# A change to a kernel

A Trainium2 kernel in Tile for eight cores. Each change is traced through the code before it is run; then its result is given, and at the end why.

## The inputs

From the reference program:

~~~python
D_MODEL = 1024
BATCH = 1
SEQ = 512
DEPTH = 1
HEAD_DIM = 64
RWKV_HEADS = 12
RWKV_WIDTH = RWKV_HEADS * HEAD_DIM
DECAY_LORA = 64
ICLR_LORA = 64
GATE_LORA = 128
ATTN_GROUPS = ((128, 1), (512, 4), (2048, 16))
HEADS_PER_GROUP = 4
ATTN_HEADS = HEADS_PER_GROUP * len(ATTN_GROUPS)
ATTN_WIDTH = ATTN_HEADS * HEAD_DIM
ATTN_OUT_WIDTH = HEADS_PER_GROUP * HEAD_DIM
ATTN_BLOCK = 128
ROPE_THETA = 10000.0
D_FF = -(-8 * D_MODEL // (3 * 256)) * 256
SHIFT_WIDTH = 3 * RWKV_WIDTH + DECAY_LORA + ICLR_LORA + GATE_LORA
IN_WIDTH = SHIFT_WIDTH + 3 * ATTN_WIDTH + 2 * D_MODEL
NORM_EPS = 1e-6
GN_EPS = 64e-5
kernel_name = "hybrid_rwkv7_dilated_attn_gated_block"
_drawn_inputs = setup_float32
def setup_float32(seed: int = 0) -> dict:
    key = jax.random.key(0)
    ks = iter(jax.random.split(key, 32))
    f32 = jnp.float32
    nrm = lambda shape, sc: jax.random.normal(next(ks), shape, f32) * sc
    L, D, RW = DEPTH, D_MODEL, RWKV_WIDTH
    return {
        "x": nrm((BATCH, SEQ, D), 1.0),
        "c": nrm((BATCH, D), 1.0),
        "w_ada": nrm((L, D, 6 * D), 0.5 * D ** -0.5),
        "b_ada": nrm((L, 6 * D), 0.02),
        "g_pre_mix": 1.0 + nrm((L, D), 0.05),
        "g_post_mix": 1.0 + nrm((L, D), 0.05),
        "w_in": nrm((L, D, IN_WIDTH), D ** -0.5),
        "mu_shift": jax.random.uniform(next(ks), (L, SHIFT_WIDTH), f32, 0.0, 1.0),
        "w0": jax.random.uniform(next(ks), (L, RW), f32, -5.0, -0.5),
        "w2": nrm((L, DECAY_LORA, RW), 0.1 * DECAY_LORA ** -0.5),
        "a0": nrm((L, RW), 0.5),
        "a2": nrm((L, ICLR_LORA, RW), 0.5 * ICLR_LORA ** -0.5),
        "g2": nrm((L, GATE_LORA, RW), GATE_LORA ** -0.5),
        "k_k": 0.85 + nrm((L, RW), 0.05),
        "k_a": 1.0 + nrm((L, RW), 0.05),
        "r_k": nrm((L, RWKV_HEADS, HEAD_DIM), 0.1),
        "lnx_w": 1.0 + nrm((L, RW), 0.05),
        "lnx_b": nrm((L, RW), 0.02),
        "w_a": nrm((L, RW, D), RW ** -0.5),
        "w_b": nrm((L, ATTN_OUT_WIDTH, D), ATTN_OUT_WIDTH ** -0.5),
        "w_out": nrm((L, D, D), D ** -0.5),
        "g_pre_ffn": 1.0 + nrm((L, D), 0.05),
        "g_post_ffn": 1.0 + nrm((L, D), 0.05),
        "w_ffn_in": nrm((L, D, 2 * D_FF), D ** -0.5),
        "w_ffn_out": nrm((L, D_FF, D), D_FF ** -0.5),
    }
def setup_float32(seed=0):
    import zlib
    import numpy as np
    out = dict(_drawn_inputs(seed))
    spreads = {}
    factors = {'g_post_mix': 3.384,
     'w2': 8.0,
     'k_k': 3.272,
     'k_a': 2.807,
     'lnx_w': 4.983,
     'lnx_b': 8.0,
     'g_pre_ffn': 2.806,
     'g_post_ffn': 4.11}
    for name, (base, spread) in spreads.items():
        noise = np.random.default_rng([zlib.crc32(name.encode()), seed]).standard_normal(out[name].shape)
        drawn = base * np.exp(spread * noise) if base else spread * noise
        out[name] = __import__('jax').numpy.asarray(drawn.astype(out[name].dtype))
    for name, factor in factors.items():
        out[name] = (out[name] * factor).astype(out[name].dtype)
    return out
def setup_inputs():
    return {k: jnp.asarray(v).astype(jnp.bfloat16) for k, v in setup_float32(0).items()}
~~~

## The kernel

This version passes the check below. Parts that the changes do not touch are left out, as marked.

~~~python
import numpy as np
import ml_dtypes
from concourse import mybir
import concourse.bass as bass
import concourse.tile as tile
AF = mybir.ActivationFunctionType
OP = mybir.AluOpType
BF = mybir.dt.bfloat16
F32 = mybir.dt.float32
U16 = mybir.dt.uint16
GROUPS = [list(range(8))]
LN2 = 0.6931471805599453
def input_shard_spec():
    return {}
def _consts():
    p = np.arange(128)[:, None]
    q = np.arange(128)[None, :]
    ident = (p == q).astype(np.float32)
    ones2 = (p // 64 == q // 64).astype(np.float32)
    pair = (p % 64 == q % 64).astype(np.float32)
    i2 = (p % 64 == np.arange(64)[None, :]).astype(np.float32)
    c64 = np.arange(64)[None, :]
# ... lines 23 to 28 left out
    def rope(t):
        ang = t[..., None] * inv
        c, s = np.cos(ang), np.sin(ang)
        return np.concatenate([c, c], -1), np.concatenate([-s, s], -1)
# ... lines 33 to 36 left out
    NEG = -1e30
# ... lines 38 to 42 left out
        to = 4 * m[:, None] + 2 * np.arange(2)[None, :] + par
# ... lines 44 to 50 left out
def kernel(tc, ins, outs, dbg=None):
# ... lines 52 to 66 left out
    with ExitStack() as es:
# ... lines 68 to 71 left out
        def swap_ps(name, bufs):
            if psx[0] is not None:
                psx[0].__exit__(None, None, None)
            psx[0] = tc.psum_pool(name=name, bufs=bufs)
            ps[0] = psx[0].__enter__()
        TAGS = dict(h2a0="hTo", fa0="xn", rcv0="xt", rcv1="wao", fa1="wae", h2a1="xn", zg="lnn", part="hT", wf="wr", x1="P", prod="tw",
                    wo0="xt", wo1="xn", w2f="ada2", wb="ada1", h2n="sq", h2T="rn", mT="na", YTr="fk", yl0="yl0", su0="enP", su1="ta", su2="tg",
                    fo="kkn", jkz="jk", jkx="jk", jkf="jk", junk2="junk")
        def T(shape, dt, name, bufs=1):
            tag = TAGS.get(name, name)
            if name[:2] in ("Qn", "Sn"):
                tag, bufs = name[:3], 2
            if name[:3] == "tmp":
                tag, bufs = "tmp", 2
            if tag in ("junk", "jk"):
                bufs = 2
            return sb.tile(shape, dt, name=name, tag=tag, bufs=bufs)
        def PS(name):
            return ps[0].tile([128, 512], F32, name=name, tag="bank")
        def PW(name):
            return ps[0].tile([128, 2, 512], F32, name=name, tag="wide")
        def PA(name):
            return pa.tile([128, 512], F32, name=name, tag="abank")
# ... lines 95 to 100 left out
        ada1 = T([128, 8, 256], BF, "ada1")
        rows = lambda n: ins[n][0].rearrange("(k p) -> k p", p=128)
        ca = T([128, 960], BF, "ca")
        prA = T([56, 128], BF, "prA")
# ... lines 105 to 116 left out
        def loads2():
# ... lines 118 to 121 left out
            nc.sync.dma_start(prB[3:5, :], mus[2304:2560].rearrange("(k p) -> k p", p=128))
            sl = lambda n: ins[n][0][bass.ds(off, 128)].unsqueeze(0)
            nc.sync.dma_start(prB[5:6, :], sl("w0"))
            nc.sync.dma_start(prB[6:7, :], sl("a0"))
# ... lines 126 to 132 left out
            nc.sync.dma_start(wr[:, :, 256:384], w_in[:, :, bass.ds(off + 1536, 128)])
        ident = ca[:, 0:128]
        ones2 = ca[:, 128:256]
        ones64 = ca[:, 256:384]
# ... lines 137 to 141 left out
        cent = ca[:, 832:960]
        b4 = lambda a: a.unsqueeze(1).broadcast_to([128, 4, 64])
        def ag(o, i, rep=None, rear=None):
            with tc.collective(replica_groups=GROUPS, shared_outs=[o], sems=1) as cc:
                (r,) = cc.sems
                inc = cc.remote_dma_broadcast_einops(o, i, remote_sem=r, repeat=rep, rearrange=rear)
                cc.wait_inc(r, inc, acquire=[o])
        cn = T([128, 16], F32, "cn")
        nc.vector.memset(cn[:, 0:8], -0.5)
# ... lines 151 to 157 left out
        nc.vector.tensor_mul(cT[:], ct[:], crow[:])
        pw0 = PA("warm0")
        for q in range(5):
            lastw = nc.tensor.matmul(pw0[:], xt[:, 0, 0:128], xt[:, 0, 0:512], start=True, stop=True)
        pm = PA("pm")
        for i in range(2):
            for k in range(8):
                with tc.issue_after(lastw.ins):
                    lastpm = nc.tensor.matmul(pm[:, i:i + 1], ada1[:, k, 128 * i:128 * i + 128], cT[:, k:k + 1], start=k == 0, stop=k == 7)
        nc.vector.tensor_copy(sm[:], pm[:, 0:2])
        pw0 = PA("warm1")
        with tc.issue_after(lastpm.ins):
            for q in range(11):
# ... lines 171 to 214 left out
        WO = []
        def loads3():
            for n in range(2):
                w_ = T([128, 4, 1024], BF, "wo%d" % n)
                WO.append(w_)
                for q in range(2):
                    nc.sync.dma_start(w_[:, 2 * q:2 * q + 2, :], wov[n][:, 2 * q:2 * q + 2, :])
        def loads4():
            w2f = T([128, 3, 1024], BF, "w2f")
            nc.gpsimd.tensor_copy(w2f[:, 0:3, 0:1], OTr[:, 7, 0:3].unsqueeze(2))
            nc.sync.dma_start(w2f[:, 0, :], wfo[bass.ds(pid * 352, 128), :])
            nc.sync.dma_start(w2f[:, 1, :], wfo[bass.ds(pid * 352 + 128, 128), :])
            nc.sync.dma_start(w2f[0:96, 2, :], wfo[bass.ds(pid * 352 + 256, 96), :])
            return w2f
# ... lines 229 to 233 left out
        for k2_ in range(4):
            pt = PS("pt")
            ptb.append(pt[:].bitcast(BF))
        for g in range(2):
            for i in (2 * g, 2 * g + 1):
# ... lines 239 to 246 left out
            for i in (2 * g, 2 * g + 1):
                lastxn = nc.vector.tensor_scalar_mul(xn[:, i, :], xt[:, i, :], rstd[:, i:i + 1])
                for k in range(8):
                    nc.tensor.transpose(ptb[k // 2][:, 512 * (k % 2) + 128 * i:512 * (k % 2) + 128 * i + 128], xn[:, i, 128 * k:128 * k + 128], ident)
        ppA = PA("ppA")
        ppAb = ppA[:].bitcast(BF)
        nc.tensor.transpose(ppAb[:, 0:56], prA[:], ident[0:56, 0:56])
        prT = T([128, 56], F32, "prT")
        with tc.issue_after(lastxn.ins):
# ... lines 256 to 263 left out
        for k2_ in range(4):
            for kk in range(2):
                k = 2 * k2_ + kk
                src = ptb[k2_][:, 512 * kk:512 * kk + 512]
                if k2_ % 2 == 0 or k == 7:
                    lasthT = nc.vector.tensor_scalar(hT[:, k, :], src, gs[:, k:k + 1], sh[:, k:k + 1], OP.mult, OP.add)
                else:
                    act(hT[:, k, :], src, AF.Identity, scale=gs[:, k:k + 1], bias=sh[:, k:k + 1])
        if dbg:
            dbg(nc, "hT", hT)
        loads3()
        ET = mybir.EngineType
        mid = ExitStack()
        mid.enter_context(tc.manual_schedule(engines={ET.PE, ET.DVE, ET.Activation}))
        ck = lambda i: slice(128 * i, 128 * i + 128)
        HS = [slice(0, 64), slice(64, 128)]
        lo_, hi_ = HS
        c4 = lambda a: a.rearrange("p (c t) -> p c t", t=128)
        c6 = lambda a: a.rearrange("p (c t) -> p c t", t=64)
        mm = nc.tensor.matmul
        ve = nc.vector
        def proj_mm(s, pj=None, ks=range(8)):
            pj = pj or PS("pj")
            for q, k in enumerate(ks):
                mm(pj[:], wr[:, k, 128 * s:128 * s + 128], hT[:, k, :], start=q == 0, stop=q == 7)
            return pj
        def proj_ev(s, pj):
            tmp = T([128, 514], BF, "tmp%d" % s)
            nc.gpsimd.memset(tmp[:, 0:1], 0.0)
            act(tmp[:, 1:513], pj[:], AF.Copy, scale=C(s))
            o = T([128, 512], BF, "shf%d" % s)
            ve.scalar_tensor_tensor(o[:], pj[:], omm[:, s:s + 1], tmp[:, 0:512], OP.mult, OP.add)
            return o
        pj3 = proj_mm(3, ks=(0, 2, 1, 4, 3, 5, 6, 7))
        ppB = PA("ppB")
        ppBb = ppB[:].bitcast(BF)
        nc.tensor.transpose(ppBb[:, 0:12], prB[:], ident[0:12, 0:12])
        prU = T([128, 12], F32, "prU")
        prV = T([128, 24], F32, "prV")
        nc.vector.tensor_copy(prU[:], ppBb[:, 0:12])
        C = lambda r: prU[:, r:r + 1]
# ... lines 305 to 313 left out
        pj1 = proj_mm(1)
        pgl = PA("pgl")
        for k in range(8):
            mm(pgl[:, 0:64], wr[:, k, 512:640], hT[:, k, bass.ds(pidt * 64, 64)], start=k == 0, stop=k == 7)
# ... lines 318 to 321 left out
        ag(pg8[:], lgs[:], rep="R p t -> S p R t")
        pwm = PA("pwm")
        mm(pwm[:], wl[0:64, :], lo[0:64, :], start=True, stop=True)
        pam = PA("pam")
        mm(pam[:], wl[64:128, :], lo[64:128, :], start=True, stop=True)
        tw = T([128, 512], F32, "tw")
# ... lines 328 to 330 left out
        P = T([128, 512], F32, "P")
# ... lines 332 to 341 left out
        pj0 = proj_mm(0)
        pn = PA("pn")
        mm(pn[:], ones2, sq[:], start=True, stop=True)
        pj2 = proj_mm(2)
# ... lines 346 to 352 left out
        WC = T([128, 4], F32, "WC")
# ... lines 354 to 360 left out
        ve.tensor_mul(k2[:], fk[:], kT[:])
        ka = T([128, 512], BF, "ka")
        nc.gpsimd.tensor_tensor(ka[:], k2[:], enP[:], OP.mult)
        ve.tensor_mul(na[:], na[:], enP[:])
        ve.tensor_mul(na[:], na[:], kk0[:])
        AR = T([128, 4, 2, 128], BF, "AR")
# ... lines 367 to 382 left out
        for h in range(2):
# ... lines 384 to 386 left out
            nc.gpsimd.tensor_scalar(n1[:], b4(i2), -1.0, 0.0, OP.mult, OP.add)
            S0.append(s0_); N1.append(n1)
            OFF.append(T([64, 4, 64], BF, "off%d" % h))
        hTo = T([128, 8, 2, 128], BF, "hTo")
        hv = hT[:].rearrange("p k (m jr r) -> p k jr m r", jr=2, r=2)
        for jr in range(2):
            nc.gpsimd.tensor_copy(hTo[:, :, jr, :], hv[:, :, jr, :, bass.ds(parp, 1)].rearrange("p k m o -> p k (m o)"))
        QK = [T([128, 448], BF, "qk%d" % jr) for jr in range(2)]
        kv0 = T([128, 4, 128], BF, "kv0")
        gsend = T([128, 4, 256], BF, "gsend")
        POS, PST = {}, {}
        hr = lambda k, i: hT[:, k, :].rearrange("p (m i) -> p i m", i=4)[:, i]
        def own(jr, ks):
            if jr not in POS:
                POS[jr] = PA("po")
            for k in ks:
                mm(POS[jr][:, 0:448], hTo[:, k, jr, :], won[:, k, :], start=k == 0, stop=k == 7)
        def own_ev(jr):
            act(QK[jr][:], POS[jr][:, 0:448], AF.Copy)
            rope_q(jr)
        def kv(i):
            if "kv" not in PST:
                PST["kv"] = PA("pkv")
            for k in range(8):
                mm(PST["kv"][:, ck(i)], hr(k, i), wst[:, k, 0:128], start=k == 0, stop=k == 7)
        def kv_ev():
            act(kv0[:], c4(PST["kv"][:]), AF.Copy)
            rope_k()
        def gate(i, ks=range(8)):
            g_ = i // 2
            if g_ not in PST:
                PST[g_] = PA("pst")
            for k in ks:
                mm(PST[g_][:, 256 * (i % 2):256 * (i % 2) + 256], hr(k, i), wst[:, k, 128:384], start=k == 0, stop=k == 7)
        def gate_ev(g_):
            sl_ = slice(2 * g_, 2 * g_ + 2)
            act(gsend[:, sl_, :], PST[g_][:].rearrange("p (i f) -> p i f", f=256), AF.Tanh, scale=0.5)
            nc.gpsimd.tensor_scalar(gsend[:, sl_, :], gsend[:, sl_, :], 0.5, 0.5, OP.mult, OP.add)
        TOK, PTK = {}, {}
        def tok(n):
            src, rhs = {"Vtk": (lambda i: vT[:, ck(i)], cent), "Atk": (lambda i: AR[:, i, 0, :], ident),
                        "Ktk": (lambda i: ka[:, ck(i)], ident), "Btk": (lambda i: bn[:, ck(i)], ident)}[n]
            pt = PTK[n] = PA("ptk")
            for q in range({"Ktk": 2}.get(n, 0)):
                mm(pt[:], ident, ka[:], start=True, stop=True)
            for i in range(4):
                if n == "Vtk":
                    mm(pt[:, ck(i)], src(i), rhs, start=True, stop=True)
                else:
                    nc.tensor.transpose(pt[:].bitcast(BF)[:, ck(i)], src(i), rhs)
        def tok_ev(n):
            o = TOK[n] = T([128, 4, 128], BF, n)
            if n == "Vtk":
                act(o[:], c4(PTK[n][:]), AF.Copy)
            else:
                ve.tensor_copy(o[:], c4(PTK[n][:].bitcast(BF)[:, 0:512]))
        def warm(rhs, n, pool=PA):
            pw_ = pool("warm")
            for q in range(n):
                mm(pw_[:], ident, rhs, start=True, stop=True)
        SC, PSC = {}, {}
        def scores(nme):
            lt, a = {"B0": (ka, 0), "B1": (ka, 1), "A1": (bn, 1)}[nme]
            pb_ = PSC[nme] = [PA("psc") for h in range(2)]
            for i in range(4):
                for h in range(2):
                    mm(pb_[h][:, ck(i)], lt[HS[h], ck(i)], AR[HS[h], i, a, :], start=True, stop=True)
        def scores_ev(nme):
            for h in range(2):
                m = T([128, 4, 128], BF, "%s%d" % (nme, h))
                if h == 0 or nme == "B1":
                    act(m[:], c4(PSC[nme][h][:]), AF.Copy)
                else:
                    ve.tensor_copy(m[:], c4(PSC[nme][h][:]))
                nc.gpsimd.affine_select(m[:], m[:], pattern=[[0, 4], [1, 128]], compare_op=OP.is_gt if nme == "B0" else OP.is_ge, fill=0.0, base=0, channel_multiplier=-1)
                SC[nme, h] = m
        RHa = T([128, 2, 4, 128], BF, "rha")
        RH = [RHa[:, h] for h in range(2)]
        PL = []
        def rhs_():
            pl = PA("pl")
            PL.append(pl)
            for h in range(2):
                for i in range(4):
                    mm(pl[:, 256 * h + 64 * i:256 * h + 64 * i + 64], SC["B0", h][:, i, :], TOK["Vtk"][:, i, 64 * h:64 * h + 64], start=True, stop=True)
        def rhs_ev():
            act(RHa[:, :, :, 0:64], PL[0][:].rearrange("p (h i d) -> p h i d", h=2, d=64), AF.Copy)
        def rhs_cp():
            for h in range(2):
                nc.gpsimd.tensor_copy(RH[h][:, :, 64:128], TOK["Atk"][:, :, 64 * h:64 * h + 64])
# ... lines 477 to 482 left out
        PB = {}
        def bonus():
            pgr = pg8[:].rearrange("p r t -> p (r t)")
            tmp = T([128, 514], BF, "tmp4")
            nc.gpsimd.memset(tmp[:, 0:1], 0.0)
            ve.tensor_scalar_mul(tmp[:, 1:513], pgr, C(4))
            pg = T([128, 512], BF, "shf4")
            ve.scalar_tensor_tensor(pg[:], pgr, omm[:, 4:5], tmp[:, 0:512], OP.mult, OP.add)
            def nxt():
                tg = T([128, 512], BF, "tg")
                actA(tg[:], pg[:], AF.Tanh, scale=0.5)
                nc.gpsimd.tensor_scalar(sg[:], tg[:], 0.5, 0.5, OP.mult, OP.add)
            return nxt
        def bonus_rkk():
            nc.gpsimd.tensor_tensor(rkk[:], rT[:], k2[:], OP.mult)
        def bonus_mm(n):
            PB[n] = PA("pb")
            mm(PB[n][:], ones2r[:] if n == "b" else g2[:], (rkk if n == "b" else sg)[:], start=True, stop=True)
        def bonus_ev():
            ve.tensor_tensor(bv[:], PB["b"][:], vT[:], OP.mult)
            act(gt[:], PB["g"][:], AF.Copy)
            def nxt():
                ve.scalar_tensor_tensor(bv[:], bv[:], C(11), gt[:], OP.add, OP.mult)
            return nxt
        sm2 = T([128, 4], F32, "sm2")
        smb = T([128, 8, 4], F32, "smb")
        PM2 = []
        def mod2(i):
            if i == 0:
                PM2.append(PA("pm2"))
                mm(PM2[0][:], ident, ka[:], start=True, stop=True)
                nc.tensor.transpose(PM2[0][:].bitcast(BF)[:, 128:152], prC[:], ident[0:24, 0:24])
            for k in range(8):
                mm(PM2[0][:, i:i + 1], ada2[:, k, 128 * i:128 * i + 128], cT[:, k:k + 1], start=k == 0, stop=k == 7)
        def mod2_ev():
            ve.tensor_copy(prV[:], PM2[0][:].bitcast(BF)[:, 128:152])
            ve.tensor_copy(sm2[:], PM2[0][:, 0:4])
            ag(smb[:], sm2[:], rep="R p f -> S p R f")
        rowb = []
        vec = T([128, 4, 8], BF, "vec")
        PRW = []
        def rows_v():
            md = T([128, 32], F32, "md")
            ve.tensor_add(md[:], smb[:].rearrange("p r f -> p (r f)"), prT[:, 16:48])
            ve.tensor_mul(vec[:, 0, :], md[:, 0:8], prV[:, 0:8])
            ve.scalar_tensor_tensor(vec[:, 1, :], md[:, 16:24], 1.0, prV[:, 8:16], OP.add, OP.mult)
            ve.tensor_copy(vec[:, 2, :], md[:, 8:16])
            ve.tensor_mul(vec[:, 3, :], md[:, 24:32], prV[:, 16:24])
        def rows_mm(v):
            pr2 = PA("prow")
            PRW.append(pr2)
            for j in range(4):
                for h in range(2):
                    mm(pr2[64 * h:64 * h + 64, ck(j)], vec[:, v, 4 * h + j:4 * h + j + 1].broadcast_to([128, 64]), ident, start=True, stop=True)
        def rows_ev(v):
            rb = T([128, 512], BF, "row%d" % v)
            act(rb[:], PRW[v][:], AF.Copy)
            rowb.append(rb)
        cck = c6(cb[:, 0:256])
        ssk = c6(cb[:, 256:512])
# ... lines 543 to 547 left out
        OT = T([128, 8, 2, 16], BF, "OT")
        PRE = {}
        QR, VO, QT, PMS, PTS = {}, {}, {}, {}, {}
        def gate_send():
            Gt = T([128, 8, 128], BF, "Gt")
            with tc.collective(replica_groups=GROUPS, shared_outs=[Gt[:]], sems=1) as cc:
                (r,) = cc.sems
                inc = 0
                for h in range(2):
                    inc += cc.remote_dma_broadcast_einops(Gt[64 * h:64 * h + 64], gsend[:, :, 128 * h:128 * h + 128], remote_sem=r, rearrange="R (S a) i f -> S (a i) R f")
                cc.wait_inc(r, inc, acquire=[Gt[:]])
            return Gt
        def rope_k():
            eng = nc.gpsimd
            k0t = T([128, 4, 64], BF, "k0t")
            eng.tensor_tensor(k0t[:], kv0[:, :, 0:64], cck, OP.mult)
            for hf in range(2):
                eng.tensor_tensor(k0r[:, :, 32 * hf:32 * hf + 32], kv0[:, :, 32 - 32 * hf:64 - 32 * hf], ssk[:, :, 32 * hf:32 * hf + 32], OP.mult)
            eng.tensor_tensor(k0r[:], k0r[:], k0t[:], OP.add)
            for dd in range(2):
                eng.tensor_copy(V0d[:, :, dd, :], kv0[:, :, 64:128])
        def rope_q(jr):
# ... lines 570 to 573 left out
            qt = T([128, 5, 64], BF, "qt%d" % jr)
            bc = lambda a, d: a.unsqueeze(1).broadcast_to([128, 5, d])
            eng.tensor_tensor(qt[:], qv, bc(cco[:, jr, :], 64), OP.mult)
            for hf in range(2):
# ... lines 578 to 583 left out
        PAT = {}
        def att_k0():
            pk = PAT["k"] = PA("pk")
            for q in range(2):
                mm(pk[:], ident, ka[:], start=True, stop=True)
            for i in range(4):
                nc.tensor.transpose(pk[:].bitcast(BF)[0:64, ck(i)], k0r[:, i, :], ident)
        def att_k0_ev():
            act(k0T[:], c4(PAT["k"][:].bitcast(BF)[0:64, 0:512]), AF.Copy)
        def att_q(jr):
            pq_ = PAT["q"] = (PA if jr == 0 else PS)("pqT")
            for q in range(1 - jr):
                mm(pq_[:], ident, ka[:], start=True, stop=True)
            for hh in range(5):
                nc.tensor.transpose(pq_[:].bitcast(BF)[0:64, ck(hh)], QR[jr][:, hh, :], ident)
        def att_q_ev(jr):
            QT[jr] = T([64, 5, 128], BF, "qT%d" % jr)
            act(QT[jr][:], c4(PAT["q"][:].bitcast(BF)[0:64, 0:640]), AF.Copy)
        def att_s(jr):
            att_s0(jr)
            att_s1(jr)
        def att_s0(jr):
            qT = QT[jr]
            s0 = PAT["s0"] = PA("s0")
            mm(s0[:], qT[:, 0, :], k0T[:].rearrange("p i t -> p (i t)"), start=True, stop=False)
            mm(s0[:], ident, co[:, 256 + 512 * jr:768 + 512 * jr], start=False, stop=True)
        def att_s1(jr):
            qT = QT[jr]
            s1 = PAT["s1"] = PA("s1")
            mm(s1[:, 0:256], ident, cb[:, 512:768], start=True, stop=False, skip_group_check=True)
            mm(s1[:, 0:128], qT[:, 1, :], qT[:, 3, :], start=False, stop=False, skip_group_check=True)
            mm(s1[:, 128:256], qT[:, 2, :], qT[:, 4, :], start=False, stop=True, skip_group_check=True)
        def att_s_ev(jr):
            s0, s1 = PAT["s0"], PAT["s1"]
            mx = T([128, 4], F32, "mx%d" % jr)
            ve.reduce_max(mx[:, 0:1], s0[:], axis=mybir.AxisListType.X)
            ve.reduce_max(mx[:, 1:2], s1[:, 0:256], axis=mybir.AxisListType.X)
            ve.tensor_scalar(mx[:, 3:4], mx[:, 0:1], mx[:, 1:2], -0.125, OP.max, OP.mult)
            def nxt():
                Pm = T([128, 768], BF, "Pm%d" % jr)
                sm_ = T([128, 4], F32, "sum%d" % jr)
                act(Pm[:, 0:512], s0[:], AF.Exp, scale=0.125, bias=mx[:, 3:4], accum_out=sm_[:, 0:1])
                act(Pm[:, 512:768], s1[:, 0:256], AF.Exp, scale=0.125, bias=mx[:, 3:4], accum_out=sm_[:, 1:2])
                def nxt2():
                    ve.tensor_add(sm_[:, 2:3], sm_[:, 0:1], sm_[:, 1:2])
                    ve.reciprocal(sm_[:, 3:4], sm_[:, 2:3])
                    ve.tensor_scalar_mul(Pm[:], Pm[:], sm_[:, 3:4])
                    PMS[jr] = Pm
                return nxt2
            return nxt
        def att_pt(jr):
            pPT = PAT["pt"] = PS("pPT")
            for b_ in range(6):
                nc.tensor.transpose(pPT[:].bitcast(BF)[:, ck(b_)], PMS[jr][:, ck(b_)], ident)
        def att_pt_ev(jr):
            PTS[jr] = T([128, 6, 128], BF, "PT%d" % jr)
            ve.tensor_copy(PTS[jr][:], c4(PAT["pt"][:].bitcast(BF)[:, 0:768]))
        def att_pv(jr):
            pO = PAT["o"] = PS("pO")
            for b_ in range(6):
                mm(pO[:, 0:128], V0d[:, b_] if b_ < 4 else VO[jr][:, b_ - 4], PTS[jr][:, b_, :], start=b_ == 0, stop=b_ == 5)
        def att_pv_ev(jr):
            act(OT[:, :, jr, :], PAT["o"][:, 0:128].rearrange("p (s m) -> p s m", m=16), AF.Copy)
        pend = []
        def L(f, *a):
            return lambda: f(*a)
        def flush():
            todo = list(pend)
            pend.clear()
            for f in todo:
                r = f()
                if callable(r):
                    pend.append(r)
        def step(pe, ev, fpe=(), fev=()):
            pe()
            ev()
            flush()
            for f in fpe:
                f()
            pend.extend(fev)
        gate(0)
        gate(1, range(4))
        pA0 = [PS("pA0") for h in range(2)]
        pN0 = [PA("pN0") for h in range(2)]
        for i in range(4):
            for u in range(2):
# ... lines 670 to 673 left out
                for h in range(2):
                    mm(pN0[h][HS[u], 64 * i:64 * i + 64], AR[HS[h], i, 0, HS[u]], bn[HS[h], 128 * i + 64 * u:128 * i + 64 * u + 64], start=True, stop=True)
        for i in range(4):
            for h in range(2):
                mm(pN0[h][lo_, 256 + 64 * i:320 + 64 * i], bn[HS[h], 128 * i:128 * i + 64], AR[HS[h], i, 0, hi_], start=True, stop=True)
        gate(1, range(4, 8))
        for h in range(2):
            ve.copy_predicated(S0[h][:], b4(mUp), c6(pA0[h][:, 0:256]))
            ve.copy_predicated(N1[h][:], b4(mLo), c6(pN0[h][:, 0:256]))
        def off_ev():
            for h in range(2):
                act(OFF[h][:], c6(pN0[h][lo_, 256:512]), AF.Copy)
        def ar1_ev():
            ve.tensor_mul(AR[:, :, 1, :], c4(rT[:]), exP[:, :, 1:129])
        def pre_ln():
            nc.scalar.preload_act_table_set("natural_log_exp_and_others")
        pend.extend([off_ev, L(gate_ev, 0), ar1_ev])
        h4, h8 = range(4), range(4, 8)
        GT = []
        fills = [
            ([L(gate, 2)], []),
            ([L(scores, "B0")], [L(scores_ev, "B0"), bonus_rkk]),
            ([L(gate, 3), L(tok, "Vtk")], [L(gate_ev, 1), L(tok_ev, "Vtk")]),
            ([L(tok, "Atk"), L(kv, 0), L(kv, 1)], [L(tok_ev, "Atk"), rhs_cp, bonus, lambda: GT.append(gate_send())]),
            ([L(kv, 2), L(kv, 3), rhs_], [rhs_ev, kv_ev]),
            ([L(scores, "A1"), L(own, 0, range(2))], [L(scores_ev, "A1")]),
            ([L(own, 0, range(2, 5)), L(bonus_mm, "b"), L(bonus_mm, "g")], [bonus_ev]),
            ([L(own, 0, range(5, 8)), L(mod2, 0), L(mod2, 1), L(mod2, 2), L(mod2, 3)], [L(own_ev, 0), mod2_ev]),
            ([L(tok, "Ktk"), L(scores, "B1")], [L(tok_ev, "Ktk"), L(L, scores_ev, "B1"), pre_ln]),
            ([L(own, 1, range(5)), L(tok, "Btk")], [L(tok_ev, "Btk")]),
        ]
        swap_ps("ps1", 2)
        cur = list(S0)
        w2_ = lambda a: a[:].rearrange("p (b i) t -> p b (i t)", b=2)
        for lev in range(5):
            qn = [T([128, 4, 64], BF, "Qn%d%d" % (h, lev)) for h in range(2)]
            sn = [T([128, 4, 64], BF, "Sn%d%d" % (h, lev)) for h in range(2)]
            pq, px = [], []
            def prod(dst, nme, l_, r_):
                for h in range(2):
                    p_ = PW(nme)
                    dst.append(p_)
                    for i, u in ((0, 0), (2, 1), (1, 0), (3, 1), (2, 0), (0, 1), (3, 0), (1, 1)):
                        mm(p_[HS[u], i // 2, 64 * (i % 2):64 * (i % 2) + 64], l_[h][HS[u], i, :], r_[h][HS[u], i, :], start=True, stop=True)
            def evq():
                for h in range(2):
                    act(w2_(qn[h]), pq[h][:, :, 0:128], AF.Copy)
            def evx():
                for h in range(2):
                    ve.scalar_tensor_tensor(w2_(sn[h]), w2_(cur[h]), 2.0, px[h][:, :, 0:128], OP.mult, OP.add)
            step(lambda: prod(pq, "pq", cur, N1), evq, *fills[2 * lev])
            step(lambda: prod(px, "px", qn, cur), evx, *fills[2 * lev + 1])
            cur = sn
        swap_ps("ps2", 4)
        ZX = [T([128, 4, 128], BF, "zx%d" % h) for h in range(2)]
        RR = [T([128, 4, 128], BF, "rr%d" % h) for h in range(2)]
        WQ = T([128, 3, 128], BF, "WQ")
# ... lines 731 to 733 left out
        G = T([128, 3, 128], BF, "G")
        M = {}
        def pe_pz():
            M["z"] = [PS("pz") for h in range(2)]
            for h in range(2):
                for i in range(4):
                    mm(M["z"][h][lo_, ck(i)], cur[h][lo_, i, :], RH[h][lo_, i, :], start=True, stop=True)
        def ev_pz():
            act(ZX[0][lo_], c4(M["z"][0][lo_, :]), AF.Copy)
            ve.tensor_copy(ZX[1][lo_], c4(M["z"][1][lo_, :]))
        def pe_p2():
            M["2"] = [PS("p2") for h in range(2)]
            M["3"] = [PS("p3") for h in range(2)]
            for h in range(2):
                for i in range(4):
                    mm(M["2"][h][hi_, ck(i)], OFF[h][:, i, :], ZX[h][lo_, i, :], start=True, stop=True)
        def ev_p2():
            act(RR[0][hi_], c4(M["2"][0][hi_, :]), AF.Copy)
            ve.tensor_copy(RR[1][hi_], c4(M["2"][1][hi_, :]))
            for h in range(2):
                for i in range(4):
                    mm(M["3"][h][hi_, ck(i)], cur[h][hi_, i, :], RR[h][hi_, i, :], start=False, stop=i == 3, skip_group_check=True)
        def pe_p3():
            for h in range(2):
                for i in range(4):
                    mm(M["3"][h][hi_, ck(i)], cur[h][hi_, i, :], RH[h][hi_, i, :], start=i == 0, stop=False, skip_group_check=True)
        def ev_p3():
            act(ZX[0][hi_], c4(M["3"][0][hi_, :]), AF.Copy)
            ve.tensor_copy(ZX[1][hi_], c4(M["3"][1][hi_, :]))
        def pe_tr():
            Vtk, Ktk, Btk = TOK["Vtk"], TOK["Ktk"], TOK["Btk"]
            pqw = M["qw"] = PS("pqw")
            pP = M["P"] = PS("pP")
            for h in range(2):
                hs = HS[h]
                for i in range(3):
                    mm(pqw[hs, 64 * i:64 * i + 64], Ktk[:, i, hs], Vtk[:, i, hs], start=True, stop=False)
                    mm(pqw[hs, 64 * i:64 * i + 64], Btk[:, i, hs], ZX[h][:, i, 0:64], start=False, stop=True)
                for i in range(1, 3):
                    mm(pP[hs, 64 * (i - 1):64 * i], ident[hs, hs], i2[hs, :], start=True, stop=False)
                    mm(pP[hs, 64 * (i - 1):64 * i], ZX[h][:, i, 64:128], Btk[:, i, hs], start=False, stop=True)
        def ev_tr():
            for h in range(2):
                hs = HS[h]
                ve.tensor_tensor(WQ[hs, :, hs], c6(M["qw"][hs, 0:192]), WC[hs, 0:3].unsqueeze(2).broadcast_to([64, 3, 64]), OP.mult)
                act(Pbd[hs, :, hs], c6(M["P"][hs, 0:128]), AF.Copy)
        def pe_G():
            pG = M["G"] = PS("pG")
            for i in range(1, 4):
                for h in range(2):
                    mm(pG[HS[h], 128 * (i - 1):128 * i], ZX[h][:, i, 64:128], SC["A1", h][:, i, :], start=True, stop=True)
        def ev_G():
            ve.tensor_tensor(G[:], c4(M["G"][:, 0:384]), AR[:, 1:4, 1, :], OP.add)
        S = [None]
        def pe_S(i):
            if i == 1:
                S.append(WQ[:, 0, :])
            M["S"] = PS("pS")
            mm(M["S"][:, 0:128], Pbd[:, i - 1, :], S[i], start=True, stop=True)
        def ev_S(i):
            s_ = T([128, 128], BF, "St%d" % i)
            ve.scalar_tensor_tensor(s_[:], M["S"][:, 0:128], WC[:, i:i + 1], WQ[:, i, :], OP.mult, OP.add)
            S.append(s_[:])
        YT = T([128, 512], BF, "YT")
        PY = {}
        def pe_y(g, u):
            if g not in PY:
                PY[g] = PS("py")
            py, i = PY[g], 2 * g + u
            o = slice(128 * u, 128 * u + 128)
            for h in range(2):
                hs = HS[h]
                mm(py[hs, o], TOK["Vtk"][:, i, hs], SC["B1", h][:, i, :], start=True, stop=False, skip_group_check=True)
                mm(py[hs, o], ZX[h][:, i, 0:64], SC["A1", h][:, i, :], start=False, stop=i == 0, skip_group_check=True)
            if i > 0:
                mm(py[:, o], S[i], G[:, i - 1, :], start=False, stop=True, skip_group_check=True)
        YW, YQ, YL, YR = [], [], [], []
        def ev_y(g):
            py = PY[g]
            cs_ = slice(256 * g, 256 * g + 256)
            ysq = T([128, 256], BF, "ysq%d" % g)
            act(ysq[:], py[:, 0:256], AF.Square)
            YQ.append(ysq)
            yw = T([128, 256], BF, "yw%d" % g)
            ve.scalar_tensor_tensor(yw[:], py[:, 0:256], C(10), gt[:, cs_], OP.mult, OP.mult)
            YW.append(yw)
        def pe_gn(g):
            M["v", g] = PS("pvr")
            mm(M["v", g][:, 0:256], ones64, YQ[g][:], start=True, stop=True)
        def ev_gn(g):
            cs_ = slice(256 * g, 256 * g + 256)
            yl = T([128, 256], F32, "yl%d" % g)
            act(yl[:], M["v", g][:, 0:256], AF.Ln, bias=cn[:, 9:10])
            rs = T([128, 256], BF, "rs%d" % g)
            act(rs[:], yl[:], AF.Exp, scale=-0.5)
            ve.tensor_mul(YW[g][:], YW[g][:], rs[:])
            ve.tensor_add(YT[:, cs_], YW[g][:], bv[:, cs_])
        def nop():
            pass
        step(pe_pz, ev_pz, [L(own, 1, range(5, 8))], [L(own_ev, 1)])
        step(lambda: (pe_p2(), pe_p3(), att_k0()), ev_p2, [L(att_q, 0)], [att_k0_ev, L(att_q_ev, 0)])
        step(nop, ev_p3)
        step(pe_tr, ev_tr, [pe_G, L(att_s0, 0)])
        step(L(pe_S, 1), lambda: (ev_S(1), ev_G()), [L(pe_y, 0, 0), lambda: mm(PY[0][:, 256:512], ident, ka[:, 0:256], start=True, stop=True)])
        step(L(pe_S, 2), L(ev_S, 2), [L(pe_y, 0, 1), L(pe_y, 1, 0), L(att_q, 1)], [L(att_q_ev, 1)])
        step(L(pe_y, 1, 1), lambda: (ev_y(0), att_s1(0), ev_y(1)))
        xps0 = att_s_ev(0)
        step(lambda: (pe_gn(0), pe_gn(1)), lambda: (ev_gn(0), ev_gn(1)), [L(att_s, 1)])
        YTr = T([128, 8, 64], BF, "YTr")
        ag(YTr[:], YT[:].rearrange("p (s t) -> p s t", t=64), rear="R p S f -> S p R f")
        wax = T([128, 512], BF, "prb")
        mg = T([128, 512], BF, "mg")
        mT = T([128, 4, 128], BF, "mT")
        pYa = []
        def pya(c_):
            p_ = PS("pYa%d" % c_)
            pYa.append(p_)
            for sl_ in range(8):
                w = (wae if sl_ % 2 == 0 else wao)[:, sl_ // 2]
                for n in range(2):
                    o = 512 * n + 256 * c_
                    mm(p_[64 * n:64 * n + 64, 0:256], YTr[:, sl_, :], w[:, o:o + 256], start=sl_ == 0, stop=sl_ == 7)
        nc.gpsimd.memset(wao[0:64], 0.0)
        warm(ka[:], 5, PS)
        xps1 = att_s_ev(1)
        nrm0 = xps0()
        nrm1 = xps1()
        nrm0()
        nrm1()
        rows_v()
        pya(0)
        att_pt(0)
        att_pt_ev(0)
        att_pt(1)
        att_pt_ev(1)
        att_pv(0)
        att_pv_ev(0)
        att_pv(1)
        att_pv_ev(1)
        pya(1)
        for v in range(4):
            rows_mm(v)
        rows_ev(0)
        rows_ev(1)
        preR = nc.scalar.preload_act_table_set("abs_reciprocal_sqrt_and_small")
        actR = act
        OTr = T([128, 8, 32], BF, "OTr")
        ag(OTr[:], OT[:].rearrange("p s j m -> p s (j m)"), rear="R p S f -> S p R f")
        OTn = T([128, 2, 64], BF, "OTn")
        Gt = GT[0]
        GA2 = T([128, 4, 128], BF, "GA2")
        GB2 = T([128, 4, 128], BF, "GB2")
        for n in range(2):
            with tc.issue_after(PRE["rope"].ins):
                nc.gpsimd.tensor_copy(GA2[64 * n:64 * n + 64], Gt[0:64, 4 * n:4 * n + 4, :])
                nc.gpsimd.tensor_copy(GB2[64 * n:64 * n + 64], Gt[64:128, 4 * n:4 * n + 4, :])
        GA2 = GA2[:].rearrange("p r f -> p (r f)")
        GB2 = GB2[:].rearrange("p r f -> p (r f)")
        cc2 = lambda c_: slice(256 * c_, 256 * c_ + 256)
        for c_ in range(2):
            ve.tensor_tensor(wax[:, cc2(c_)], pYa[c_][:, 0:256], GA2[:, cc2(c_)], OP.mult)
        for h in (1, 0):
            hs = HS[h]
            for jp in range(2):
                eng = (nc.gpsimd, ve)[h]
                eng.tensor_copy(OTn[hs, jp, :].rearrange("p (m j r) -> p r j m", j=2, r=2),
                                OTr[hs, 4 * jp + 2 * h:4 * jp + 2 * h + 2, :].rearrange("p r (j m) -> p r j m", j=2))
        w2f = loads4()
        gmr = rowb[0]
        es.callback(lambda: psx[0].__exit__(None, None, None))
        mid.close()
        pairf = T([128, 128], F32, "pairf")
        nc.gpsimd.tensor_copy(pairf[:], pairb)
        es.enter_context(tc.manual_schedule(engines={ET.PE, ET.DVE, ET.Activation}))
        pYb = [PS("pYb0"), PS("pYb1")]
        for c_ in range(2):
            for j in range(2):
# ... lines 911 to 915 left out
        for c_ in range(2):
            pmt = PA("pmt")
            pmb = pmt[:].bitcast(BF)
            for jj in range(2):
                nc.tensor.transpose(pmb[:, ck(jj)], mg[:, ck(2 * c_ + jj)], ident)
            act(mT[:, 2 * c_:2 * c_ + 2, :], pmb[:, 0:256].rearrange("p (k t) -> p k t", t=128), AF.Copy)
        rows_ev(2)
        rows_ev(3)
        gmr, gsr, shr, gfr = rowb
        pZ = [PS("pZ0"), PS("pZ1")]
        for j in range(4):
            for n in range(2):
                for c_ in range(2):
                    for h in range(2):
                        o = 512 * h + 256 * c_
                        nc.tensor.matmul(pZ[c_][64 * h:64 * h + 64, 0:256], mT[:, j, 64 * n:64 * n + 64], WO[n][:, j, o:o + 256],
                                         start=j == 0 and n == 0, stop=j == 3 and n == 1)
        warm(gmr[:], 4)
        def rms_sq(src, st, tag):
            for c_ in range(2):
                jk = T([128, 256], BF, "jk" + tag)
                act(jk[:], src(c_), AF.Square, accum_out=st[:, c_:c_ + 1])
        def rms_rstd(st, tag, f):
            pst_ = PA("pst" + tag)
            for c_ in range(2):
                nc.tensor.matmul(pst_[:, 0:1], pairf[:], st[:, c_:c_ + 1], start=c_ == 0, stop=c_ == 1)
            return f(st[:, 3:4], pst_[:, 0:1], AF.Abs_reciprocal_sqrt, bias=cn[:, 10:11])
        st3 = [T([128, 4], F32, "st" + t) for t in "zxf"]
        x1 = T([128, 512], F32, "x1")
        zg = T([128, 512], F32, "zg")
        rms_sq(lambda c_: pZ[c_][:, 0:256], st3[0], "z")
        for c_ in (1, 0):
            nc.vector.tensor_tensor(zg[:, cc2(c_)], pZ[c_][:, 0:256], gmr[:, cc2(c_)], OP.mult)
        rms_rstd(st3[0], "z", actR)
        warm(gmr[:], 5)
        for c_ in range(2):
            nc.vector.scalar_tensor_tensor(x1[:, cc2(c_)], zg[:, cc2(c_)], st3[0][:, 3:4], xo[:, cc2(c_)], OP.mult, OP.add)
        rms_sq(lambda c_: x1[:, cc2(c_)], st3[1], "x")
        for c_ in range(2):
            nc.vector.tensor_tensor(zg[:, cc2(c_)], x1[:, cc2(c_)], gsr[:, cc2(c_)], OP.mult)
        lastB = rms_rstd(st3[1], "x", actR)
        warm(gmr[:], 3)
        with tc.issue_after(lastB.ins):
            preS = nc.scalar.preload_act_table_set("silu_and_others")
        h2n = T([128, 512], BF, "h2n")
        h2T = T([128, 2, 4, 64], BF, "h2T")
        h2a = [T([128, 8, 4, 64], BF, "h2a%d" % c_) for c_ in range(2)]
        with tc.collective(replica_groups=GROUPS, shared_outs=[h2a[0][:], h2a[1][:]], sems=2) as cc:
            incs = []
            for c_ in range(2):
                nc.vector.scalar_tensor_tensor(h2n[:, cc2(c_)], zg[:, cc2(c_)], st3[1][:, 3:4], shr[:, cc2(c_)], OP.mult, OP.add)
                ph = PS("ph")
                phb = ph[:].bitcast(BF)
                for jj in range(2):
                    nc.tensor.transpose(phb[:, ck(jj)], h2n[:, ck(2 * c_ + jj)], ident)
                nc.vector.tensor_copy(h2T[:, c_], phb[:, 0:256].rearrange("p (k t) -> p k t", t=64))
                incs.append(cc.remote_dma_broadcast_einops(h2a[c_][:], h2T[:, c_], remote_sem=cc.sems[c_], repeat="R p k t -> S p R k t"))
            for c_ in range(2):
                cc.wait_inc(cc.sems[c_], incs[c_], acquire=[h2a[c_][:]])
        warm(h2n[:], 8)
        fT = T([128, 3, 512], BF, "fT")
        MS = (128, 128, 96)
        PU = [PS("pu%d" % mt) for mt in range(3)]
        PG = [PA("pgf%d" % mt) for mt in range(3)]
        for c_ in range(2):
            for mt in range(3):
                M = MS[mt]
                for p_, o in ((PU[mt], 128 * mt), (PG[mt], 352 + 128 * mt)):
                    for q in range(4):
                        k = 4 * (q % 2) + 2 * c_ + q // 2
                        nc.tensor.matmul(p_[0:M, :], wf[:, k, o:o + M], h2a[c_][:, :, q, :], start=c_ == 0 and q == 0, stop=c_ == 1 and q == 3)
        for mt in range(3):
            M = MS[mt]
            su = T([128, 512], BF, "su%d" % mt)
            with tc.issue_after(preS.ins):
                lastS = act(su[0:M, :], PU[mt][0:M, :], AF.Silu)
            nc.vector.tensor_tensor(fT[0:M, mt, :], PG[mt][0:M, :], su[0:M, :], OP.mult)
        with tc.issue_after(lastS.ins):
            preF = nc.scalar.preload_act_table_set("abs_reciprocal_sqrt_and_small")
        def actF(*a, **k):
            with tc.issue_after(preF.ins):
                return act(*a, **k)
        part = T([128, 4, 4, 256], BF, "part")
        rcv = [T([128, 8, 256], BF, "rcv%d" % c_) for c_ in range(2)]
        groups = [(c_, h, i) for c_ in range(2) for h in range(2) for i in range(4)]
        PFS = {}
        def pf_mm(g, mts):
            c_, h, i = g
            if g not in PFS:
                PFS[g] = (PS if i % 2 == 0 else PA)("pf")
            for mt in mts:
                M = MS[mt]
                lt = fT[0:M, mt, :].rearrange("p (m i) -> p i m", i=4)[:, i]
                o = 512 * h + 256 * c_
                nc.tensor.matmul(PFS[g][:, 0:256], lt, w2f[0:M, mt, o:o + 256], start=mt == 0, stop=mt == 2)
        with tc.collective(replica_groups=GROUPS, shared_outs=[rcv[0][:], rcv[1][:]], sems=2) as cc:
            incs = [0, 0]
            for g in groups[:6]:
                pf_mm(g, (0, 1))
            for n_, g in enumerate(groups):
                c_, h, i = g
                pf_mm(g, (2,) if n_ < 6 else (0, 1, 2))
                if i % 2 == 0:
                    nc.vector.tensor_copy(part[:, 2 * c_ + h, i, :], PFS[g][:, 0:256])
                else:
                    act(part[:, 2 * c_ + h, i, :], PFS[g][:, 0:256], AF.Copy)
                if i == 3:
                    incs[c_] += cc.remote_dma_broadcast_einops(rcv[c_][64 * h:64 * h + 64], part[:, 2 * c_ + h], remote_sem=cc.sems[c_], rearrange="R (S a) i d -> S (a i) R d")
            for c_ in range(2):
                cc.wait_inc(cc.sems[c_], incs[c_], acquire=[rcv[c_][:]])
        pF = []
        for c_ in range(2):
            pf = PS("pF%d" % c_)
            for R in range(8):
                nc.tensor.matmul(pf[:, 0:256], ident, rcv[c_][:, R, :], start=R == 0, stop=R == 7)
            pF.append(pf)
            jk = T([128, 256], BF, "jkf")
            actF(jk[:], pf[:, 0:256], AF.Square, accum_out=st3[2][:, c_:c_ + 1])
            nc.vector.tensor_tensor(zg[:, cc2(c_)], pf[:, 0:256], gfr[:, cc2(c_)], OP.mult)
        rms_rstd(st3[2], "f", actF)
        fo = T([128, 512], BF, "fo")
        ov = outs[0][0].rearrange("(r t) d -> t r d", t=64)
        pcs = [(c_, h) for c_ in range(2) for h in range(2)]
        fa = [T([128, 8, 256], BF, "fa%d" % c_) for c_ in range(2)]
        with tc.collective(replica_groups=GROUPS, shared_outs=[fa[0][:], fa[1][:]], sems=4) as cc:
            incs = []
            for c_ in range(2):
                nc.vector.scalar_tensor_tensor(fo[:, cc2(c_)], zg[:, cc2(c_)], st3[2][:, 3:4], x1[:, cc2(c_)], OP.mult, OP.add)
                for h in range(2):
                    hs = slice(64 * h, 64 * h + 64)
                    incs.append(cc.remote_dma_broadcast_einops(fa[c_][hs], fo[hs, cc2(c_)], remote_sem=cc.sems[2 * c_ + h], repeat="R p d -> S p R d"))
            for q, (c_, h) in enumerate(pcs):
                cc.wait_inc(cc.sems[q], incs[q], acquire=[fa[c_][64 * h:64 * h + 64]])
        for q, (c_, h) in enumerate(pcs):
            (nc.sync if q % 2 == 0 else nc.scalar).dma_start(ov[:, :, 512 * h + 256 * c_:512 * h + 256 * c_ + 256], fa[c_][64 * h:64 * h + 64])
~~~

## The check

Each version is built for the chip and then run in the instruction-level simulator with its race detector on. The run must end, and the outputs must be finite and agree with the reference within bounds. A version can fail by a data race, a semaphore race, a deadlock, NaN or inf, wrong values, a read of memory that it has not written, or a refusal by the build. The simulator fills memory that was never written with NaN and refuses most reads of bytes that still belong to an earlier tile. Tile gives a tile its slot at its first write; tiles of one tag take their slots in the order in which the code first writes them, while other ready work may be reordered; a deadlock over slots is found when the kernel is built.

## Change 1, to the kernel above

~~~diff
--- before.py
+++ after.py
@@ -509,8 +509,7 @@
         PM2 = []
         def mod2(i):
             if i == 0:
-                PM2.append(PA("pm2"))
-                mm(PM2[0][:], ident, ka[:], start=True, stop=True)
+                PM2.append(PS("pm2"))
                 nc.tensor.transpose(PM2[0][:].bitcast(BF)[:, 128:152], prC[:], ident[0:24, 0:24])
             for k in range(8):
                 mm(PM2[0][:, i:i + 1], ada2[:, k, 128 * i:128 * i + 128], cT[:, k:k + 1], start=k == 0, stop=k == 7)
@@ -698,7 +697,7 @@
             ([L(kv, 2), L(kv, 3), rhs_], [rhs_ev, kv_ev]),
             ([L(scores, "A1"), L(own, 0, range(2))], [L(scores_ev, "A1")]),
             ([L(own, 0, range(2, 5)), L(bonus_mm, "b"), L(bonus_mm, "g")], [bonus_ev]),
-            ([L(own, 0, range(5, 8)), L(mod2, 0), L(mod2, 1), L(mod2, 2), L(mod2, 3)], [L(own_ev, 0), mod2_ev]),
+            ([L(own, 0, range(5, 8))], [L(own_ev, 0)]),
             ([L(tok, "Ktk"), L(scores, "B1")], [L(tok_ev, "Ktk"), L(L, scores_ev, "B1"), pre_ln]),
             ([L(own, 1, range(5)), L(tok, "Btk")], [L(tok_ev, "Btk")]),
         ]
@@ -839,6 +838,8 @@
         step(L(pe_y, 1, 1), lambda: (ev_y(0), att_s1(0), ev_y(1)))
         xps0 = att_s_ev(0)
         step(lambda: (pe_gn(0), pe_gn(1)), lambda: (ev_gn(0), ev_gn(1)), [L(att_s, 1)])
+        for i in range(4):
+            mod2(i)
         YTr = T([128, 8, 64], BF, "YTr")
         ag(YTr[:], YT[:].rearrange("p (s t) -> p s t", t=64), rear="R p S f -> S p R f")
         wax = T([128, 512], BF, "prb")
@@ -854,13 +855,13 @@
                     o = 512 * n + 256 * c_
                     mm(p_[64 * n:64 * n + 64, 0:256], YTr[:, sl_, :], w[:, o:o + 256], start=sl_ == 0, stop=sl_ == 7)
         nc.gpsimd.memset(wao[0:64], 0.0)
-        warm(ka[:], 5, PS)
+        warm(ka[:], 3, PS)
         xps1 = att_s_ev(1)
+        mod2_ev()
         nrm0 = xps0()
         nrm1 = xps1()
         nrm0()
         nrm1()
-        rows_v()
         pya(0)
         att_pt(0)
         att_pt_ev(0)
@@ -871,6 +872,7 @@
         att_pv(1)
         att_pv_ev(1)
         pya(1)
+        rows_v()
         for v in range(4):
             rows_mm(v)
         rows_ev(0)
@@ -964,6 +966,8 @@
             incs = []
             for c_ in range(2):
                 nc.vector.scalar_tensor_tensor(h2n[:, cc2(c_)], zg[:, cc2(c_)], st3[1][:, 3:4], shr[:, cc2(c_)], OP.mult, OP.add)
+                if c_ == 1:
+                    warm(gmr[:], 2)
                 ph = PS("ph")
                 phb = ph[:].bitcast(BF)
                 for jj in range(2):
@@ -1005,7 +1009,7 @@
                 PFS[g] = (PS if i % 2 == 0 else PA)("pf")
             for mt in mts:
                 M = MS[mt]
-                lt = fT[0:M, mt, :].rearrange("p (m i) -> p i m", i=4)[:, i]
+                lt = fT[0:M, mt, :].rearrange("p (s i a) -> p i s a", i=4, a=16)[:, i]
                 o = 512 * h + 256 * c_
                 nc.tensor.matmul(PFS[g][:, 0:256], lt, w2f[0:M, mt, o:o + 256], start=mt == 0, stop=mt == 2)
         with tc.collective(replica_groups=GROUPS, shared_outs=[rcv[0][:], rcv[1][:]], sems=2) as cc:
@@ -1019,8 +1023,10 @@
                     nc.vector.tensor_copy(part[:, 2 * c_ + h, i, :], PFS[g][:, 0:256])
                 else:
                     act(part[:, 2 * c_ + h, i, :], PFS[g][:, 0:256], AF.Copy)
-                if i == 3:
-                    incs[c_] += cc.remote_dma_broadcast_einops(rcv[c_][64 * h:64 * h + 64], part[:, 2 * c_ + h], remote_sem=cc.sems[c_], rearrange="R (S a) i d -> S (a i) R d")
+                last = c_ == 1 and h == 1
+                if i == 3 or (last and i == 1):
+                    i0 = 2 if last and i == 3 else 0
+                    incs[c_] += cc.remote_dma_broadcast_einops(rcv[c_][64 * h + 16 * i0:64 * h + 16 * i + 16], part[:, 2 * c_ + h, i0:i + 1], remote_sem=cc.sems[c_], rearrange="R (S a) i d -> S (i a) R d")
             for c_ in range(2):
                 cc.wait_inc(cc.sems[c_], incs[c_], acquire=[rcv[c_][:]])
         pF = []
~~~

### Trace

1. The hunks, in order.
 - (a) `mod2`: `pm2` moves from `PA` (tag "abank") to `PS` (tag "bank"), and the full-bank `mm(PM2[0][:], ident, ka[:])` goes.
 - (b) Fill 7 loses four `mod2` calls and `mod2_ev`.
 - (c) The four `mod2` calls follow the `pe_gn` step.
 - (d) `warm(ka[:], 5, PS)` drops to 3. `mod2_ev()` follows `att_s_ev(1)`, and `rows_v()` leaves that place.
 - (e) `rows_v()` now follows `pya(1)`.
 - (f) `warm(gmr[:], 2)` is added inside the h2 collective at `c_ == 1`.
 - (g) `lt` takes columns as (s i a).
 - (h) The last `part` group is sent in two pieces, and the rearrange becomes `S (i a) R d`.

2. (a) Does dropping the whole-bank matmul leave bytes read but not written?
 - The transpose writes bf16 columns 128:152, bytes 256 to 303, which are fp32 words 64 to 75. The count is 24, even and aligned; the Trainium skill's PSUM page says a 2-byte transpose with unit step then lands each element at its own address.
 - The matmuls write fp32 columns 0 to 3: i=0 column 0, i=1 column 1, i=3 column 3.
 - `mod2_ev` reads `[:, 128:152]` in bf16 and `[:, 0:4]` in fp32, exactly the written bytes.
 - Each column runs k=0 with start to k=7 with stop before the next i starts, so a later clear of the bank's bits meets only finished sums. Data is not cleared by it. Every read byte has a writer.

3. (a, c) Which pool does `PS` reach? `PS` evaluates `ps[0]` at call time; the last swap was `swap_ps("ps2", 4)`, so the pool is open with four single-bank slots.
 - The "bank" sequence near the new tile is: pS(1), py0, pS(2), py1, pqT, pvr0, pvr1, pm2, warm, pYa0, pPT0, pPT1, pO0, pO1, pYa1.
 - When pm2 is written, py0 and py1 have their readers in `ev_y(0)` and `ev_y(1)`, issued in the previous step. pqT has its reader `att_q_ev(1)`, flushed in that step. At most pvr0 and pvr1 are pending, with `Ln` reads in `ev_gn`. None of these readers needs a later PE instruction.

4. Can pm2 plus the long-lived pYa0 run the pool out?
 - pYa0 is held until the `wax` multiply. pm2 is freed by `mod2_ev`, two DVE copies that need only the PE work of `mod2`, already earlier on PE.
 - DVE order is `att_s_ev(1)`, `mod2_ev`, the `nrm` operations, `att_pt_ev(0)`. No DVE instruction before `mod2_ev` waits on pYa0 or pPT: `att_s_ev(1)` waits for s0 and s1 of jr=1, which precede `mod2` on PE.
 - pPT0, pPT1, pO0 and pO1 can then circulate through the other three slots, each freed by its evacuation. pYa1 follows pO1. Even if pO1 took pYa0's slot, `wax` for c_=0 needs pYa0, `GA2` and, ahead of it on DVE, `rows_v`; none needs pO1. No cycle forms.

5. (a, b) On the PA side pm2 disappears between the `pb` tiles and `ptk` of "Ktk". po(0) still has `own_ev(0)` as its reader in the next flush, so holding time does not grow. Later, s0 and s1 for both jr are four abank tiles, and their Exp reads are `xps0()` and `xps1()`. `mod2` sits after `att_s(1)` on PE but asks for no abank slot, so it cannot stall there.

6. (b, c) Do the operands of the moved work still live? `ada2` shares its slot with `w2f` only, and `w2f` is first written in `loads4()`, after `mod2` in program order; Tile makes that write wait for the PE reads. `cT` and `prC` are in no TAGS entry as a target, so no printed tile replaces them. The loading lines of `prC` are left out, and the change does not touch them.

7. (d, e) Who reads `prV`, `smb` and `vec`, and when?
 - `mod2_ev` writes `prV` and `sm2`, then gathers into `smb`. `rows_v` comes after `pya(1)`, and `rows_mm(0..3)` after `rows_v`, so all four `vec` rows are written before their first read. No printed earlier line reads `rowb`.
 - The smb gather now comes after the YTr gather and before OTr on every core alike, each with its own collective and semaphore from `ag`. smb's input depends on `mod2` only; YTr's input, YT, depends on `ev_gn`. Neither sends data that awaits the other, so the cores cannot block in a ring. The wait's queue is hidden in the builder, yet either order is satisfiable.
 - PE waits in `rows_mm` for `rows_v`, which needs earlier DVE work and smb. It does not close back on PE.

8. (f) `warm(gmr[:], 2)` takes an abank tile with operands ident and gmr, both bf16 and complete. The tile has no reader, so it frees after the second matmul. `pstx` has its activation reader already issued. PG takes three abank tiles later. The first chunk's `ph` is on the other tag. It adds delay only.

9. (g, h) Is the token order still right?
 - Before: column 4m+i gave row m=16S+a, and destination row 4a+i. Now 512 = 8·4·16: row 16s+a of pf i is token 64s+16i+a. Sent to S=s as `(i a)`, it lands at 16i+a, the local token.
 - First: s=0,i=0,a=0 is token 0, row 0. Middle: s=3,i=2,a=5 is token 229 = 192+37; row 37. Last: s=7,i=3,a=15 is token 511; row 63. x1 uses the same local rows.
 - `lt` has 8·16 = 128 stationary columns, element steps 64 and 1 within the partition; only dim 0 selects partitions, so the SBUF rule on partitions holds. For mt=2 it covers 96 partitions, matching `w2f[0:96]`.

10. (h) The pieces.
 - c_=0 and h=0 of c_=1: at i=3, i0=0, rows 64h to 64h+63, `part[..., 0:4]`.
 - c_=1,h=1: at i=1, i0=0, rows 64 to 95, source i 0:2; a=16, i=2 gives 32 rows. At i=3, i0=2, rows 96 to 127, source 2:4. The rows tile 64:128 exactly, without overlap.
 - `part` slots i=2 and 3 are written after the early send, in bytes it does not read.
 - sems[0] receives two increments, sems[1] three; `incs[1]` sums all three, and the single wait acquires `rcv[1]` only at that total. An early piece cannot satisfy it.

11. Weighing: no fault followed through. The riskiest new access is the (i a) scatter with the split at rows 96 to 127; `lt`'s "(s i a)" together with `incs[c_] +=` closes it. The remaining doubt is whether the builder takes the two-step stationary pattern and the 32-row broadcast. The forecast is a pass.

Verdict before the run: it passes the check (chance of passing: 86 in 100).

### Result

The version was refused by the build.

~~~text
AssertionError: matmul: the stationary operand (lhsT) lowers to [[1536, 128], [64, 8], [1, 16]], which must be a [K, M] pattern with exactly one free dimension (got 3 dims including the partition dim); slice or rearrange lhsT so its free dims merge (the compiler back end: "RHS AP can only have one free dimension")
~~~

## Why change 1 failed

Another version passed the same check. Against the failing version:

~~~diff
--- before.py
+++ after.py
@@ -993,7 +993,8 @@
             su = T([128, 512], BF, "su%d" % mt)
             with tc.issue_after(preS.ins):
                 lastS = act(su[0:M, :], PU[mt][0:M, :], AF.Silu)
-            nc.vector.tensor_tensor(fT[0:M, mt, :], PG[mt][0:M, :], su[0:M, :], OP.mult)
+            sia = lambda a: a.rearrange("p (s i a) -> p s i a", i=4, a=16)
+            nc.vector.tensor_tensor(fT[0:M, mt, :].rearrange("p (i s a) -> p s i a", i=4, a=16), sia(PG[mt][0:M, :]), sia(su[0:M, :]), OP.mult)
         with tc.issue_after(lastS.ins):
             preF = nc.scalar.preload_act_table_set("abs_reciprocal_sqrt_and_small")
         def actF(*a, **k):
@@ -1009,7 +1010,7 @@
                 PFS[g] = (PS if i % 2 == 0 else PA)("pf")
             for mt in mts:
                 M = MS[mt]
-                lt = fT[0:M, mt, :].rearrange("p (s i a) -> p i s a", i=4, a=16)[:, i]
+                lt = fT[0:M, mt, 128 * i:128 * i + 128]
                 o = 512 * h + 256 * c_
                 nc.tensor.matmul(PFS[g][:, 0:256], lt, w2f[0:M, mt, o:o + 256], start=mt == 0, stop=mt == 2)
         with tc.collective(replica_groups=GROUPS, shared_outs=[rcv[0][:], rcv[1][:]], sems=2) as cc:
~~~

The refused operand is `lt = fT[0:M, mt, :].rearrange("p (s i a) -> p i s a", i=4, a=16)[:, i]`, handed to `nc.tensor.matmul` as the stationary operand. With 512 = 8·4·16, fixing `i` leaves s with step 64 and count 8, and a with step 1 and count 16. Sixteen steps of 1 end at 16, not 64, so the two dimensions cannot merge. The message shows exactly that: `[[1536, 128], [64, 8], [1, 16]]`, where 1536 = 3·512 is the row of `fT` and 128 is M for mt=0 or 1. The rule, stated by the message, is that lhsT must have one free dimension. The replaced `"p (m i) -> p i m"` gave one dimension, step 4 and count 128, which is why the earlier form was accepted.

The repair moves the permutation to the producer. The vector `tensor_tensor` reads PG and `su` as (s i a) and writes `fT` as (i s a), so group i occupies columns 128i to 128i+127, and `lt = fT[0:M, mt, 128 * i:128 * i + 128]` has one dimension of step 1. Column 16s+a of the slice is still token 64s+16i+a. This cures the fault: the same product is formed from a legal operand.

On a chip. The build refuses this version, so no program exists and nothing reaches a chip.

The trace in hindsight. Step 9 went wrong. It said "`lt` has 8·16 = 128 stationary columns, element steps 64 and 1 within the partition; only dim 0 selects partitions, so the SBUF rule on partitions holds." The steps and counts are right, but legality was judged by the partition rule alone; how many free dimensions a stationary operand may have was not tested. The printed code held a warning: the old `lt` reduces to a single step of 4, and the other stationary operands printed in the kernel are slices or views that lower to one free dimension, such as `vec[...].broadcast_to([128, 64])`. `V0d[:, b_]` is indexed with two free dimensions, but the kernel that uses it builds, so those two merge. Two steps, 64 and 1, that do not merge were therefore a new kind of operand.

Step 11 named "the two-step stationary pattern" as a remaining doubt, yet ranked the scatter as riskiest and forecast a pass. Its claim that `lt`'s "(s i a)" together with `incs[c_] +=` closes that risk settles token order and counts, not whether the matmul is accepted. The token arithmetic of step 9 agrees with the passing version.

To carry over. When a change alters the view passed as a matmul's stationary operand, write out its [step, count] pairs and check that the free dimensions merge into one; correct element order does not make the operand legal.
